# A change to a kernel

A Trainium2 kernel in raw Bass. Each change is traced through the code before it is run; then its result is given, and at the end why.

## The inputs

From the reference program:

~~~python
D_MODEL = 1024
BATCH = 1
SEQ = 512
DEPTH = 2
CHUNK = 64
NORM_EPS = 1e-6
FFN_HALF = 0.5
D_FF = 2816
A_HEAD_DIM = 64
A_WIDTH = D_MODEL // 2
A_HEADS = A_WIDTH // A_HEAD_DIM
W_LORA = 64
A_LORA = 64
G_LORA = 128
GN_EPS = 64e-5
A_PROJ = 3 * A_WIDTH + W_LORA + A_LORA + G_LORA
A_SPLITS = (A_WIDTH, 2 * A_WIDTH, 3 * A_WIDTH, 3 * A_WIDTH + W_LORA,
            3 * A_WIDTH + W_LORA + A_LORA)
B_WIDTH = D_MODEL // 2
B_BLOCKS = 8
B_BLOCK_DIM = B_WIDTH // B_BLOCKS
CONV_WIDTH = 4
LRU_C = 8.0
IN_PROJ = A_PROJ + 2 * B_WIDTH
C_HEAD_DIM = 64
C_HEADS = D_MODEL // C_HEAD_DIM
C_WIDTH = C_HEADS * C_HEAD_DIM
Q_BLOCK = 128
HEAD_DIM = 64
A_GROUPS = 4
A_WIDTH_2 = A_GROUPS * HEAD_DIM
A_CHUNK = 128
B_HEADS = 4
B_WIDTH_2 = B_HEADS * HEAD_DIM
RET_CHUNK = 128
ROPE_BASE = 10000.0
C_HEADS_2 = 8
C_KV_HEADS = 2
C_WIDTH_2 = C_HEADS_2 * HEAD_DIM
C_KV_WIDTH = C_KV_HEADS * HEAD_DIM
CMP_BLOCK = 32
CMP_STRIDE = 16
SEL_BLOCK = 64
N_SEL = 8
WINDOW = 512
CONV_WIDTH_2 = 3
def setup_inputs(seed=0):
    out = dict(first_inputs(seed))
    for name, value in second_inputs(seed + 1).items():
        if name != "x":
            out[name + "_2"] = value
    return out
def setup_inputs(seed=0):
    import zlib
    import numpy as np
    out = dict(_drawn_inputs(seed))
    spreads = {}
    factors = {'l0_k_k': 3.532, 'l0_gate_a_b': 8.0, 'l0_gate_x_b': 8.0}
    for name, (base, spread) in spreads.items():
        noise = np.random.default_rng([zlib.crc32(name.encode()), seed]).standard_normal(out[name].shape)
        drawn = base * np.exp(spread * noise) if base else spread * noise
        out[name] = __import__('jax').numpy.asarray(drawn.astype(out[name].dtype))
    for name, factor in factors.items():
        out[name] = (out[name] * factor).astype(out[name].dtype)
    return out
~~~

## The kernel

This version passes the check below. Parts that the changes do not touch are left out, as marked.

~~~python
import numpy as np
import concourse.bass as bass
from concourse import mybir
from contextlib import ExitStack
F32 = mybir.dt.float32
F32R = mybir.dt.float32r
ALU = mybir.AluOpType
ACT = mybir.ActivationFunctionType
AX = mybir.AxisListType.X
T = 512
D = 1024
DFF = 2816
NF = 22
CH = 8
NRAW = 4
NSPL = 4
ADA_EVERY = 3
N_ADA = 96
ALPHA = 4.0 ** 0.25
def param_columns():
    cols = []
# ... lines 22 to 31 left out
    at, out = 0, {}
# ... lines 33 to 36 left out
PC, NPC = param_columns()
# ... lines 38 to 46 left out
def constants():
# ... lines 48 to 82 left out
    at, where, arr = 0, {}, []
# ... lines 84 to 90 left out
FFN1, MIX0, FFN2, FFN3, MIX1, FFN4, HYB0, CONV0, HYB1, CONV1 = range(10)
NAMES = {FFN1: "l0_ffn1", FFN2: "l0_ffn2", FFN3: "l1_ffn1", FFN4: "l1_ffn2"}
# ... lines 93 to 99 stand in the diff
    def did(self, *events):
        self.count += 1
        for event in events:
            self.table[event] = (self.handle.name, self.count)
        return self.handle
# ... lines 105 to 107 left out
    def wait_ge(self, *events):
        for event in events:
            if not self.table:
                continue
            name, count = self.table[event]
            if self.passed.get(name, 0) < count:
                self.passed[name] = count
                self.engine.wait_ge(self.handles[name], count)
# ... lines 116 to 118 left out
        self.at, self.where, self.former = 0, {}, {}
# ... lines 120 to 131 left out
    def before(self, *name):
        return self.former[name]
# ... lines 134 to 139 left out
PROJ0 = [14, 15, 16, 17, 18, 19, 20, 21, 12, 13, 4, 5, 6, 7, 0, 1, 2, 3, 8, 9, 10, 11]
# ... lines 141 to 146 stand in the diff
def build(nc, a, order, known):
    ctx = ExitStack()
    with ctx:
# ... lines 150 to 157 left out
        def place(name, cols, dt=F32, at=None):
            if at is None:
                at = cur[0]
                cur[0] += -(-cols * 4 // 32) * 32
            return nc.alloc_sbuf_tensor_at(name, [128, cols], dt, offset=at), at
        X, _ = place("X", 8 * T)
        RAW, _ = place("RAW", NRAW * CH * 128)
        SPH, _ = place("SPH", NSPL * CH * 128, F32R)
        SPL, _ = place("SPL", NSPL * CH * 128, F32R)
        HH, h_at = place("HH", 8 * T, F32R)
        HL, _ = place("HL", 8 * T, F32R)
        Yh, _ = place("Yh", 8 * T, at=h_at)
        AH, a_at = place("AH", NF * T, F32R)
        AL, _ = place("AL", NF * T, F32R)
        WK, _ = place("WK", 2 * NF * T, at=a_at)
        SCR, _ = place("SCR", 5 * T)
        ACC, _ = place("ACC", T)
        RS, _ = place("RS", T)
        ADA, _ = place("ADA", 1024)
        PCT, _ = place("PCT", NPC)
# ... lines 178 to 183 stand in the diff
        SCRX = SML[:, 16:48]
        assert cur[0] <= nc.sbuf_usable_end, cur[0] - nc.sbuf_usable_end
        banks = [ctx.enter_context(nc.psum_tensor(f"ps{i}", [128, 512], F32)) for i in range(8)]
        pe_done, act_done = signal("s_tensor_done"), signal("s_scalar_done")
        dve_done, pool_done = signal("s_vector_done"), signal("s_gpsimd_done")
# ... lines 189 to 202 left out
        def hp(k, lo=0, hi=T):
            return HH[:, k * T + lo:k * T + hi], HL[:, k * T + lo:k * T + hi]
        def pc(name, i=0, n=1):
            return PCT[:, PC[name] + i:PC[name] + i + n]
        def xt(k):
            return X[:, k * T:(k + 1) * T]
# ... lines 209 to 214 left out
        def modc(l, o, k, n=1):
            return MOD[:, l * 48 + o * 8 + k:l * 48 + o * 8 + k + n]
        IDENT, MEANM, BD = CST[:, 0:128], CST[:, 128:256], CST[:, 256:384]
        ONE, EPS6, EPS5, EPSG = SML[:, 0:1], SML[:, 1:2], SML[:, 2:3], SML[:, 3:4]
        def item_of(n):
            return n + min(n // 2, N_ADA)
# ... lines 221 to 235 left out
        def hyb_places(s):
# ... lines 237 to 240 left out
            H.update(C1=C1, PERM=C1[:, 0:128], CAUS=C1[:, 128:256], COS=C1[:, 256:768], SIN=C1[:, 768:1280],
# ... lines 242 to 250 left out
                     PT=[WK[:, (29 + 3 * i) * T:(29 + 3 * i) * T + 1280] for i in range(2)],
# ... lines 252 to 257 stand in the diff
            return [("ysc", s - 1, 6), ("ysc", s - 1, 7)] if s else []
        def hyb_done(s):
            return [("nsl", s, 3)]
        ps = Ring([b for b in banks])
        scr = Ring([SCR[:, i * T:(i + 1) * T] for i in range(5)])
# ... lines 263 to 498 left out
        def tensor_program(e):
            w = Waits(e, handles, known)
            tile = [0]
            def begin_chunk(c):
# ... lines 503 to 509 stand in the diff
                    mm.then_inc(pe_done.did(("adamm", b)))
            def blocks(name, k0, c0, n=1):
                c, p = tile[0] // CH, tile[0] % CH
                if p == 0:
                    begin_chunk(c)
                for i in range(n):
                    order.append((name, k0, c0 + 128 * i))
                tile[0] += n
                o = (c % NSPL) * 1024 + p * 128
                used = [("used", c)] if tile[0] % CH == 0 else []
                return SPH[:, o:o + 128 * n], SPL[:, o:o + 128 * n], used
            def wmm(out, block, rhs, start, stop, *done):
                wh, wl, used = blocks(*block)
                e.matmul(out, wh, rhs[0], start=start, stop=False)
                e.matmul(out, wh, rhs[1], start=False, stop=False)
                mm = e.matmul(out, wl, rhs[0], start=False, stop=stop)
                if used or done:
# ... lines 527 to 538 stand in the diff
                    wmm(ps["proj", s, i][:], (wname, k * 128, c0), hp(k), k == 0, k == 7,
                        *([("proj", s, i)] if k == 7 else []))
            def project_tokens(s, grp, n, wname, c0):
                for c in range(4):
                    w.wait_ge(*ps.before("vp", s, grp, c))
                for k in range(8):
                    wh, wl, used = blocks(wname, k * 128, c0, 4)
                    for c in range(4):
                        hh, hl = hp(k, 128 * c, 128 * c + 128)
# ... lines 548 to 576 left out
            def ffn(s):
                n = NAMES[s]
                cols = [c0 + m * 128 for m in range(NF) for c0 in (0, DFF)]
# ... lines 580 to 585 left out
            def conv(s):
                l = (s - CONV0) // 2
                cols = [c0 + m * 128 for m in range(NF) for c0 in (0, DFF)]
# ... lines 589 to 594 left out
            def mix0(s):
                cols = [128 * m for m in PROJ0]
# ... lines 597 to 754 left out
            def mix1(s):
                cols = [128 * m for m in range(16)]
# ... lines 757 to 797 left out
                def values(h):
                    p0, at = 64 * (h % 2), stick["AT"][h % 2]
# ... lines 800 to 815 left out
            def hyb(s):
                l = (s - HYB0) // 2
                wn = f"w_in_2{l}"
                cols = [128 * m for m in range(16)]
# ... lines 820 to 963 left out
                ready = [("sgl", s, 0), ("sgl", s, 1), ("gnl", s, 0), ("gnl", s, 1)] + [("nsl", s, r) for r in range(4)]
# ... lines 965 to 967 left out
            stages = [ffn, mix0, ffn, ffn, mix1, ffn, hyb, conv, hyb, conv]
            for s in range(a["last"] + 1):
                stages[s](s)
        def scalar_program(e):
            w = Waits(e, handles, known)
            halved = [0]
            def halve_to(c):
                while halved[0] <= min(c, a["chunks"] - 1):
                    n = halved[0]
                    w.wait_ge(("raw", item_of(n)), *([("used", n - NSPL)] if n >= NSPL else []))
                    q, r = n % NSPL * 1024, item_of(n) % NRAW * 1024
                    e.activation(SPH[:, q:q + 1024], RAW[:, r:r + 1024], ACT.Copy).then_inc(hi_ready.did(("hi", n)))
                    halved[0] += 1
            def ln_exp_table():
                e.preload_act_table_set("natural_log_exp_and_others")
            def rsqrt_of(src, out, eps, scale, first, second):
                ln_exp_table()
                e.activation(out, src, ACT.Ln, bias=eps, scale=scale).then_inc(act_done.did(first))
                w.wait_ge(first)
                e.activation(out, out, ACT.Exp, scale=-0.5).then_inc(act_done.did(second))
            def rsqrt_of_x(s, *free):
                w.wait_ge(("xsum", s), *free)
# ... lines 990 to 996 stand in the diff
                        w.wait_ge(("out", s, 0), ("xsum", s), *([("rcolp",)] if s == MIX1 else []))
                        e.activation(ACC[:], ps["out", s, 0][:], ACT.Square).then_inc(act_done.did(("ysq", s, 0)))
                    else:
                        w.wait_ge(("out", s, m), *scr.before("yq", s, m))
                        e.activation(scr["yq", s, m], ps["out", s, m][:], ACT.Square).then_inc(
                            act_done.did(("ysq", s, m)))
            def rsqrt_of_y(s, *free):
                w.wait_ge(("ysum", s), *free)
                rsqrt_of(ps["ysum", s][:], RS[:], EPS6, 1.0, ("yln", s), ("yrs", s))
            def next_tile(s, k, free):
                if s > a["last"]:
                    return
                hi, lo = hp(k)
                if s in GAINS:
                    w.wait_ge(("x", s, k), free)
                    e.activation(hi, xt(k), ACT.Copy, scale=pc(GAINS[s], k)).then_inc(act_done.did(("hh", s, k)))
                    if k == 0:
                        w.wait_ge(*([("ysum", s - 1)] if s else []))
                        e.activation(ACC[:], xt(0), ACT.Square).then_inc(act_done.did(("xsq", s, 0)))
                    else:
                        w.wait_ge(*scr.before("xq", s, k))
                        e.activation(scr["xq", s, k], xt(k), ACT.Square).then_inc(act_done.did(("xsq", s, k)))
# ... lines 1019 to 1037 stand in the diff
                XB, GB = [14, 15, 16, 17], [18, 19, 20, 21]
                M2, Av, IU = [22, 23, 24, 25], [26, 27, 28, 29], [30, 31, 32, 33]
# ... lines 1040 to 1046 stand in the diff
                        for j in range(4):
# ... lines 1048 to 1065 left out
                    else:
                        w.wait_ge(("lam8",), ("iu", j), ("gta", j))
                        e.activation(wk(M2[j]), wk(Av[j]), ACT.Tanh, scale=s2[:, j:j + 1],
                                     bias=s2[:, j:j + 1]).then_inc(act_done.did(("gt2", j)))
                        e.activation(wk(Av[j]), wk(Av[j]), ACT.Exp, scale=s1[:, j:j + 1],
                                     bias=s1[:, j:j + 1]).then_inc(act_done.did(("a_", j)))
# ... lines 1072 to 1078 stand in the diff
                        e.activation(s2, s2, ACT.Exp).then_inc(act_done.did(("lam_exp",)))
                        w.wait_ge(("lam_exp",))
                        e.activation(s2, s2, ACT.Ln, bias=ONE).then_inc(act_done.did(("lam_ln",)))
                    if i >= 8:
                        m = PROJ0[i]
                        w.wait_ge(("pe0", i), ("om",), *ah_free(s))
                        e.activation(wk(unit[m]), scr["pc0", i], ACT.Copy, scale=om[:, m:m + 1]).then_inc(
# ... lines 1086 to 1164 left out
                for j, seg in skewed(4, 3):
# ... lines 1166 to 1169 left out
                    elif seg == 2:
                        w.wait_ge(("fvar", j))
                        rsqrt_of(ps["fvar", j][:], q, EPSG, 1.0 / 64, ("fln", j), ("frs", j))
                        w.wait_ge(("fo", j))
# ... lines 1174 to 1189 stand in the diff
                        w.wait_ge(("vp", s, half, c), ("rcol",), *ah_free(s))
                        e.activation(wk(16 + 2 * c, 2)[:, 512 * half:512 * half + 512], ps["vp", s, half, c][:], ACT.Copy,
                                     scale=rcol[:, c:c + 1]).then_inc(act_done.did(("v", half, c)))
# ... lines 1193 to 1228 left out
                def values(h):
                    if h % 2:
                        w.wait_ge(("val", h), ("vp", s, 1, 3))
                        e.activation(hp(h // 2)[0], ps["ob", h // 2][:], ACT.Copy).then_inc(
                            act_done.did(("ah1", h // 2)))
                scores(0)
                for h in range(16):
                    weights(h)
                    if h < 15:
                        scores(h + 1)
# ... lines 1239 to 1250 stand in the diff
                    e.activation(Y[:, m * T:(m + 1) * T], ps["out", s, m][:], ACT.Copy, scale=modc(l, o, m)).then_inc(
                        act_done.did(("y0", s, m)))
            def layer_norm(s, gname, bname, *free):
                Y = Yh if s in (CONV0, CONV1) else Ya
                for k in range(8):
                    w.wait_ge(("yc", s, k), *scr.before("yq", s, k))
                    e.activation(scr["yq", s, k], Y[:, k * T:(k + 1) * T], ACT.Square).then_inc(
                        act_done.did(("ysq", s, k, "made")))
# ... lines 1259 to 1273 stand in the diff
                        e.activation(g, ps["proj", s, i][:], ACT.Identity, scale=pc(cwn, 88 + mt),
# ... lines 1275 to 1280 left out
                scaled_out(s, l, 5, ("proj", s, 2 * NF - 1))
                layer_norm(s, f"ln2_g_2{l}", f"ln2_b_2{l}", *rs_free(s))
            def hyb(s):
                l = (s - HYB0) // 2
# ... lines 1285 to 1291 stand in the diff
                        e.activation(wk(i), ps["proj", s, i][:], f, scale=sc).then_inc(act_done.did(("pj", s, i)))
                for grp in range(2):
                    halve_to(BASE[s] + 16 + 4 * grp + 3 + AHEAD)
# ... lines 1295 to 1359 left out
                for n in range(16):
# ... lines 1361 to 1367 left out
                    if n % 4 == 3:
                        w.wait_ge(("sval", s, n))
                        e.activation(hp(4 + r)[0], ps["so", s, r][:], ACT.Copy).then_inc(act_done.did(("nsh", s, r)))
                scaled_out(s, l, 2, *hyb_done(s))
                layer_norm(s, f"ln1_g_2{l}", f"ln1_b_2{l}", *rs_free(s))
            w.wait_ge(("pc",), ("boot_pool",))
            cs = pc("c_2", 0, 8)
# ... lines 1375 to 1382 stand in the diff
                stages[s](s)
# ... lines 1384 to 1389 stand in the diff
                r = item_of_ada(i) % NRAW * 1024
# ... lines 1391 to 1418 stand in the diff
                if s in GAINS:
                    w.wait_ge(("hh", s, k))
# ... lines 1421 to 1457 stand in the diff
                        dve_done.did(("gate", s, m)))
                    w.wait_ge(("proj", s, 2 * m + 1), *scr.before("u", s, m))
                    e.tensor_tensor(u, ps["proj", s, 2 * m + 1][:], RS[:], ALU.mult).then_inc(
# ... lines 1461 to 1467 left out
            def mix0(s):
# ... lines 1469 to 1507 left out
                def lru_iu(j):
                    xc = wk(IU[j])
                    w.wait_ge(("gtx", j), ("conv", j))
# ... lines 1511 to 1517 stand in the diff
                        e.tensor_tensor(wk((XB + GB)[i]), ps["proj", s, i][:], RS[:], ALU.mult).then_inc(
                            dve_done.did(("pe0", i)))
                    else:
                        c, u = scr["pc0", i], wk(unit[m])
                        w.wait_ge(("proj", s, i), *scr.before("pc0", i))
                        e.tensor_tensor(c, ps["proj", s, i][:], RS[:], ALU.mult).then_inc(dve_done.did(("pe0", i)))
# ... lines 1524 to 1625 left out
                        e.tensor_tensor(v4(MX["T", hf]), v4(ps["nt", c, hf][:]), bc4(IDENT), ALU.add).then_inc(
                            dve_done.did(("t", c, hf, 0)))
# ... lines 1628 to 1632 left out
                                e.tensor_tensor(MX["T", hf], MX["T", hf], ps["dt", c, hf, lv][:], ALU.add).then_inc(
                                    dve_done.did(("t", c, hf, lv)))
# ... lines 1635 to 1660 left out
                for j, seg in skewed(4, 3):
# ... lines 1662 to 1666 left out
                    elif seg == 2:
# ... lines 1668 to 1676 left out
                        hi, lo = hp(j)
                        w.wait_ge(("mh", j), ("fo", j))
                        e.tensor_tensor(lo, y, hi.bitcast(F32), ALU.subtract).then_inc(dve_done.did(("ml", j)))
                copies_of_out(s)
# ... lines 1681 to 1687 stand in the diff
                halve_to(BASE[s] + 23 + AHEAD)
# ... lines 1689 to 1727 left out
                postnorm(s, "l1_mix_post_g")
# ... lines 1729 to 1738 stand in the diff
                    y = Y[:, k * T:(k + 1) * T]
# ... lines 1740 to 1759 stand in the diff
                        e.scalar_tensor_tensor(g[:, 1:T], b[:, 0:T - 1], pc(cwn, 44 + mt), g[:, 1:T], ALU.mult,
# ... lines 1761 to 1770 left out
                layer_norm(s)
            def hyb(s):
                l = (s - HYB0) // 2
                H = hyb_places(s)
# ... lines 1775 to 1781 stand in the diff
                for grp in range(2):
                    halve_to(BASE[s] + 16 + 4 * grp + 3 + AHEAD)
# ... lines 1784 to 1802 left out
                def blocks(kv, src):
                    for hf in range(2):
                        pos = H["pos" + kv][:, 16 * hf:16 * hf + 16].rearrange("p (i o) -> p i o",
                                                                             o=1).broadcast_to([128, 16, 31])
                        x = wk(src)[:, 16 * hf:16 * hf + 496].rearrange("p (j i) -> p i j", i=16)
                        w.wait_ge(("sm2", s), *([("kcp", s)] if kv == "v" else []))
                        b = e.tensor_tensor(H["Gv"][:, 16 * hf:16 * hf + 16, :], x, pos, ALU.add)
                    b.then_inc(dve_done.did(("cblk", s, kv)))
# ... lines 1811 to 1960 left out
                layer_norm(s)
            def mods_ready():
# ... lines 1963 to 1968 stand in the diff
                g = pc(n + "_post_g", 0, 8)
                h = e.tensor_scalar(g, g, 0.5, None, ALU.mult)
# ... lines 1971 to 1978 stand in the diff
                if s == FFN4:
                    w.wait_ge(("mod", 11))
                    mods_ready()
                stages[s](s)
        def gpsimd_program(e):
            w = Waits(e, handles, known)
# ... lines 1985 to 2023 stand in the diff
                e.memset(RM, 1.0).then_inc(pool_done.did(("rm1",)))
                w.wait_ge(("rm1",))
                e.memset(RM.rearrange("p (c t) -> p c t", c=4)[:, :, 0:1], 0.0).then_inc(pool_done.did(("rm",)))
                w.wait_ge(("prep_dd",))
                e.memset(S, 0.0).then_inc(pool_done.did(("state", 0)))
# ... lines 2029 to 2050 left out
                    inverse(0, i)
# ... lines 2052 to 2058 stand in the diff
                    q = 256 if kt == 3 else 0
# ... lines 2060 to 2063 left out
                def end_tile(h, kt):
                    w.wait_ge(("zl", h, kt))
                    cut(zy(h, kt)).then_inc(pool_done.did(("zcut", h, kt)))
# ... lines 2067 to 2081 left out
                def weights(h):
                    for kt in range(3, -1, -1):
                        n, o = 512 - 128 * kt, off[kt]
                        w.wait_ge(("att", h, kt))
                        cut(stick["AT"][h % 2][:, o:o + n]).then_inc(pool_done.did(("cut", h, kt)))
                scores(0)
                for h in range(16):
# ... lines 2089 to 2095 stand in the diff
                e.memset(H["KC"], 0.0).then_inc(pool_done.did(("kc0", s)))
# ... lines 2097 to 2109 stand in the diff
            def load_to(j):
                while items[0] <= j:
                    i = items[0]
                    is_ada = i % 3 == 2 and i // 3 < N_ADA
                    n = i // 3 if is_ada else i - min((i + 1) // 3, N_ADA)
                    items[0] += 1
                    if not is_ada and n >= a["chunks"]:
                        continue
                    if i >= NRAW:
                        f = i - NRAW
                        if f % 3 == 2 and f // 3 < N_ADA:
                            w.wait_ge(("ada", f // 3))
                        else:
                            w.wait_ge(("lo", f - min((f + 1) // 3, N_ADA)))
                    r = i % NRAW
                    e.dma_start(RAW[:, r * 1024:(r + 1) * 1024], a["wa"][n] if is_ada else a["ws"][n]).then_inc(
                        landing(raw_landed[r], ("raw", i)), 16)
# ... lines 2127 to 2129 left out
            for k in range(8):
                e.dma_start(xt(k), a["x"][:, k * T:(k + 1) * T]).then_inc(landing(x_landed[k], ("x", 0, k)), 16)
                if k < 3:
                    load_to(k)
            e.dma_start(CST[:], consts(["ident", "mean", "bd"])).then_inc(landing(cst_landed, ("cst",)), 16)
            for s in range(a["last"] + 1):
                if s == MIX0:
# ... lines 2137 to 2143 stand in the diff
                elif s == MIX1:
# ... lines 2145 to 2148 left out
                elif s in (HYB0, HYB1):
                    ahead(s)
                    H = hyb_places(s)
                    w.wait_ge(*ah_free(s), ("sufl",) if s == HYB0 else ("tables2", HYB0))
                    e.dma_start(WK[:, 23 * T:23 * T + NSM2], a["sm2"][(s - HYB0) // 2]).then_inc(
# ... lines 2154 to 2206 left out
def small_arrays(inputs):
    pc = np.zeros((128, NPC), np.float32)
# ... lines 2209 to 2223 left out
    for l in range(2):
        def at(n):
# ... lines 2226 to 2261 left out
    pc, sm1, sm2 = small_arrays(inputs)
# ... lines 2263 to 2272 left out
~~~

## The check

Each version is built for the chip and then run in the instruction-level simulator with its race detector on. The run must end, and the outputs must be finite and agree with the reference within bounds. A version can fail by a data race, a semaphore race, a deadlock, NaN or inf, wrong values, a read of memory that it has not written, or a refusal by the build. The simulator fills memory that was never written with NaN and refuses most reads of bytes that still belong to an earlier tile.

## Change 1, to the kernel above

~~~diff
--- before.py
+++ after.py
@@ -93,7 +93,7 @@
 CHUNKS = [66, 30, 66, 66, 32, 66, 32, 66, 32, 66]
 BASE = [sum(CHUNKS[:s]) for s in range(10)]
 N_CHUNKS = sum(CHUNKS)
-AHEAD = 2
+AHEAD = 4
 class Signal:
     def __init__(self, handle, table):
         self.handle, self.table, self.count = handle, table, 0
@@ -141,6 +141,8 @@
 STEPS_INV, STEPS_CHUNK = 14, 7
 GAINS = {FFN1: "l0_ffn1_pre_g", MIX0: "l0_mix_pre_g", FFN2: "l0_ffn2_pre_g", FFN3: "l1_ffn1_pre_g",
          MIX1: "l1_mix_pre_g", FFN4: "l1_ffn2_pre_g"}
+LN_NEXT = {HYB0: ("ln1_g_20", "ln1_b_20", 0, 3), CONV0: ("ln2_g_20", "ln2_b_20", 1, 0),
+           HYB1: ("ln1_g_21", "ln1_b_21", 1, 3)}
 CHUNKS_OUT = [22, 8, 22, 22, 8, 22, 8, 22, 8, 22]
 HYB_STEPS = [("gn", 0), ("soft", 0, 0), ("cv", 0), ("gn", 1), ("soft", 1, 0), ("cv", 1), ("soft", 0, 1), ("cv", 2),
              ("gn", 2), ("cv", 3), ("soft", 1, 1)]
@@ -178,6 +180,7 @@
         CST, _ = place("CST", 3 * 128)
         MOD, _ = place("MOD", 96)
         SML, _ = place("SML", 48)
+        LNM, _ = place("LNM", 48)
         Ya, _ = place("Ya", 8 * T, at=a_at)
         YLa, _ = place("YLa", 4 * T, at=h_at)
         YLb, _ = place("YLb", 4 * T, at=h_at + 8 * T * 4)
@@ -252,6 +255,11 @@
                      ST=[wk(4)[:, 16 * i:16 * i + 16] for i in range(3)], CA=AH[:, 5 * T:5 * T + 128],
                      IR=AH[:, 5 * T + 128:5 * T + 256])
             return H
+        def ahead_of(s, i):
+            return BASE[s] + max(8, i + AHEAD)
+        boot_halves = [0, 0, 1, 2, 2, 3, 4, 5]
+        def ahead_of_out(s, m):
+            return BASE[s] + CHUNKS[s] - 1 + min(AHEAD + -((7 - m) * CHUNKS_OUT[s] // 8) - 1, AHEAD - 1)
         def ah_free(s):
             return [] if s == 0 else [("x", s, 7)] if s - 1 in (MIX0, MIX1, HYB0, HYB1) else [("out", s - 1, 7)]
         def rs_free(s):
@@ -503,7 +511,7 @@
                 w.wait_ge(("lo", c))
                 if c % 16 == 14 and c < 2 * N_ADA:
                     b = c // 16
-                    w.wait_ge(("ada", c // 2), *ps.before("adamm", b))
+                    w.wait_ge(("ada", 8 * b + 7), *ps.before("adamm", b))
                     for m in range(8):
                         mm = e.matmul(ps["adamm", b][:, m:m + 1], ADA[:, m * 128:(m + 1) * 128], ONE, start=True,
                                       stop=True)
@@ -527,12 +535,21 @@
                     mm.then_inc(pe_done.did(*used, *done))
             def project_first(s, wname, cols):
                 for k in range(8):
+                    hh, hl = hp(k)
+                    halves = []
+                    w.wait_ge(("hh", s, k))
                     for i in range(6):
                         if k == 0:
                             w.wait_ge(*ps.before("proj", s, i))
-                        w.wait_ge(("hl", s, k))
-                        wmm(ps["proj", s, i][:], (wname, k * 128, cols[i]), hp(k), k == 0, k == 7,
-                            *([("proj", s, i)] if k == 7 else []))
+                        wh, wl, used = blocks(wname, k * 128, cols[i])
+                        halves.append((wh, used))
+                        e.matmul(ps["proj", s, i][:], wh, hh, start=k == 0, stop=False)
+                        e.matmul(ps["proj", s, i][:], wl, hh, start=False, stop=False)
+                    w.wait_ge(("hl", s, k))
+                    for i, (wh, used) in enumerate(halves):
+                        mm = e.matmul(ps["proj", s, i][:], wh, hl, start=False, stop=k == 7)
+                        if used or k == 7:
+                            mm.then_inc(pe_done.did(*used, *([("proj", s, i)] if k == 7 else [])))
             def project(s, i, wname, c0):
                 w.wait_ge(*ps.before("proj", s, i))
                 for k in range(8):
@@ -990,7 +1007,7 @@
                 rsqrt_of(ps["xsum", s][:], RS[:], EPS6, 1.0, ("xln", s), ("rs", s))
             def squares_of_out(s):
                 for m in range(8):
-                    halve_to(BASE[s] + CHUNKS[s] - 1 + AHEAD - (7 - m) * CHUNKS_OUT[s] // 8)
+                    halve_to(ahead_of_out(s, m))
                     if m == 7:
                         ln_exp_table()
                     if m == 0:
@@ -1019,19 +1036,22 @@
                 else:
                     w.wait_ge(("hx", s, k), free)
                     e.activation(hi, scr["hx", s, k], ACT.Copy).then_inc(act_done.did(("hh", s, k)))
+            def next_tiles(s):
+                for k in range(8):
+                    next_tile(s, k, ("out", s - 1, 7))
+                    if k % 2:
+                        halve_to(BASE[s] + 3 + k // 2)
             def ffn(s):
-                halve_to(BASE[s] + 5 + AHEAD)
                 rsqrt_of_x(s, *rs_free(s))
                 for m in range(NF):
-                    halve_to(BASE[s] + max(5, 2 * m + 1) + AHEAD)
+                    halve_to(ahead_of(s, 2 * m + 1))
                     w.wait_ge(("gate", s, m))
                     e.activation(scr["g", s, m], scr["g", s, m], ACT.Silu).then_inc(act_done.did(("silu", s, m)))
                     w.wait_ge(("prod", s, m), *ah_free(s))
                     e.activation(ah(m), scr["g", s, m], ACT.Copy).then_inc(act_done.did(("ah", s, m)))
                 squares_of_out(s)
                 rsqrt_of_y(s, ("up", s, NF - 1))
-                for k in range(8):
-                    next_tile(s + 1, k, ("out", s, 7))
+                next_tiles(s + 1)
             def mix0(s):
                 om = SCRX
                 s1, s2 = om[:, 16:20], om[:, 20:24]
@@ -1040,7 +1060,6 @@
                 R, LO, GLO = [0, 1, 2, 3], 12, 13
                 unit = {12: 12, 13: 13, **{4 + j: 4 + j for j in range(4)}, **{j: j for j in range(4)},
                         **{8 + j: 8 + j for j in range(4)}}
-                halve_to(BASE[s] + 5 + AHEAD)
                 rsqrt_of_x(s, *rs_free(s))
                 def lru(j, seg):
                     if j == "scan":
@@ -1072,7 +1091,7 @@
                         w.wait_ge(("a_", j), *scr.before("gq", j))
                         e.activation(scr["gq", j], wk(Av[j]), ACT.Square).then_inc(act_done.did(("a2", j)))
                 for i in range(22):
-                    halve_to(BASE[s] + max(5, i) + AHEAD)
+                    halve_to(ahead_of(s, i))
                     if i == 7:
                         w.wait_ge(("lam_min",))
                         ln_exp_table()
@@ -1174,16 +1193,14 @@
                         e.activation(hp(j)[0], wk(R[j]), ACT.Copy).then_inc(act_done.did(("mh", j)))
                 squares_of_out(s)
                 rsqrt_of_y(s, ("pw0", 21))
-                for k in range(8):
-                    next_tile(s + 1, k, ("out", s, 7))
+                next_tiles(s + 1)
             def mix1(s):
-                halve_to(BASE[s] + 5 + AHEAD)
                 rsqrt_of_x(s, *rs_free(s))
                 w.wait_ge(("rcolp",))
                 rcol = SCRX[:, 0:4]
                 rsqrt_of(ps["rcolp",][:, 0:4], rcol, EPS6, 1.0, ("rcln",), ("rcol",))
                 for i in range(6, 16):
-                    halve_to(BASE[s] + i + AHEAD)
+                    halve_to(ahead_of(s, i))
                 for half in range(2):
                     halve_to(BASE[s] + 16 + 4 * half + 3 + AHEAD)
                     for c in range(4):
@@ -1239,12 +1256,11 @@
                     values(h)
                 squares_of_out(s)
                 rsqrt_of_y(s, ("qk", 15))
-                for k in range(8):
-                    next_tile(s + 1, k, ("out", s, 7))
+                next_tiles(s + 1)
             def scaled_out(s, l, o, *free):
                 Y = Yh if s in (CONV0, CONV1) else Ya
                 for m in range(8):
-                    halve_to(BASE[s] + CHUNKS[s] - 1 + AHEAD - (7 - m) * CHUNKS_OUT[s] // 8)
+                    halve_to(ahead_of_out(s, m))
                     if m == 7:
                         ln_exp_table()
                     w.wait_ge(("out", s, m), ("mods",), *free)
@@ -1259,15 +1275,17 @@
                 w.wait_ge(("yvar", s), *free)
                 rsqrt_of(ps["yvar", s][:], RS[:], EPS5, 1.0, ("yln", s), ("yrs", s))
                 for k in range(8):
+                    next_tile(s + 1, k, ("out", s, 7))
                     w.wait_ge(("ysc", s, k))
                     e.activation(xt(k), Y[:, k * T:(k + 1) * T], ACT.Identity, scale=pc(gname, k),
                                  bias=pc(bname, k)).then_inc(act_done.did(("x", s + 1, k)))
-                    next_tile(s + 1, k, ("out", s, 7))
+                    if k % 2 and s < a["last"]:
+                        halve_to(BASE[s + 1] + 3 + k // 2)
             def conv(s):
                 l = (s - CONV0) // 2
                 cwn, cbn = f"conv_w_2{l}", f"conv_b_2{l}"
                 for m in range(NF):
-                    halve_to(BASE[s] + max(5, 2 * m + 1) + AHEAD)
+                    halve_to(ahead_of(s, 2 * m + 1))
                     for i, mt, nm in ((2 * m, m, "g"), (2 * m + 1, NF + m, "u")):
                         g = scr[nm, s, m]
                         w.wait_ge(("proj", s, i), *scr.before(nm, s, m))
@@ -1285,7 +1303,7 @@
                 H = hyb_places(s)
                 U, QB, GB, QC = [0, 1], [2, 3], [6, 7], [8, 9, 10, 11]
                 for i in range(16):
-                    halve_to(BASE[s] + max(5, i) + AHEAD)
+                    halve_to(ahead_of(s, i))
                     if i in U or i in GB or i in QC:
                         f, sc = (ACT.Gelu_apprx_tanh, 1.0) if i in U else (ACT.Silu, 1.0) if i in GB else (ACT.Copy, 0.125)
                         w.wait_ge(("proj", s, i), *ah_free(s))
@@ -1375,8 +1393,7 @@
             e.activation(cs, cs, ACT.Silu).then_inc(act_done.did(("cond",)))
             for k in range(8):
                 next_tile(FFN1, k, ("boot_pool",))
-                if k in (0, 3):
-                    halve_to(k // 3)
+                halve_to(boot_halves[k])
             w.wait_ge(("cst",))
             stages = [ffn, mix0, ffn, ffn, mix1, ffn, hyb, conv, hyb, conv]
             for s in range(a["last"] + 1):
@@ -1384,6 +1401,11 @@
         def vector_program(e):
             w = Waits(e, handles, known)
             halved = [0]
+            def mods(b):
+                l, o = b // 6, b % 6
+                w.wait_ge(("adamm", b))
+                e.tensor_tensor(MOD[:, b * 8:b * 8 + 8], ps["adamm", b][:, 0:8], pc(f"b_ada_2{l}", 8 * o, 8),
+                                ALU.add).then_inc(dve_done.did(("mod", b)))
             def ada(i):
                 b, k = i // 8, i % 8
                 c = pc("c_2", k)
@@ -1391,28 +1413,31 @@
                 raw = RAW[:, r:r + 1024]
                 w.wait_ge(("raw", item_of_ada(i)))
                 if k == 0:
-                    w.wait_ge(("cond",), *([("adamm", b - 1)] if b else []))
+                    if b:
+                        mods(b - 1)
+                    w.wait_ge(("cond",))
                     e.tensor_scalar(ADA[:], raw, c, None, ALU.mult).then_inc(dve_done.did(("ada", i)))
                 else:
                     w.wait_ge(("ada", i - 1))
                     e.scalar_tensor_tensor(ADA[:], raw, c, ADA[:], ALU.mult, ALU.add).then_inc(
                         dve_done.did(("ada", i)))
-                if k == 7:
-                    l, o = b // 6, b % 6
-                    w.wait_ge(("adamm", b))
-                    e.tensor_tensor(MOD[:, b * 8:b * 8 + 8], ps["adamm", b][:, 0:8], pc(f"b_ada_2{l}", 8 * o, 8),
-                                    ALU.add).then_inc(dve_done.did(("mod", b)))
             def halve_to(c):
                 while halved[0] <= min(c, a["chunks"] - 1):
                     n = halved[0]
                     if n % 2 == 0 and 0 < n <= 2 * N_ADA:
                         ada(n // 2 - 1)
+                    if n == 2 * N_ADA + 2:
+                        mods(N_ADA // 8 - 1)
                     w.wait_ge(("hi", n))
                     q, r = n % NSPL * 1024, item_of(n) % NRAW * 1024
                     e.tensor_tensor(SPL[:, q:q + 1024], RAW[:, r:r + 1024], SPH[:, q:q + 1024].bitcast(F32),
                                     ALU.subtract).then_inc(lo_ready.did(("lo", n)))
                     halved[0] += 1
-            def next_tile(s, k):
+            def add_square(s, k):
+                if s <= a["last"] and s in GAINS and k:
+                    w.wait_ge(("xsq", s, k), *([("xacc", s, k - 1)] if k > 1 else []))
+                    e.tensor_tensor(ACC[:], ACC[:], scr["xq", s, k], ALU.add).then_inc(dve_done.did(("xacc", s, k)))
+            def next_tile(s, k, after_hx=None):
                 if s > a["last"]:
                     return
                 hi, lo = hp(k)
@@ -1421,37 +1446,52 @@
                     e.scalar_tensor_tensor(lo, xt(k), pc(GAINS[s], k), hi.bitcast(F32), ALU.mult,
                                            ALU.subtract).then_inc(dve_done.did(("hl", s, k)))
                 else:
-                    l, o = (s - HYB0) // 2, 0 if s in (HYB0, HYB1) else 3
                     t = scr["hx", s, k]
-                    w.wait_ge(("x", s, k), ("mods",), *scr.before("hx", s, k))
-                    e.tensor_scalar(t, xt(k), modc(l, o + 1, k), modc(l, o, k), ALU.mult, ALU.add).then_inc(
-                        dve_done.did(("hx", s, k)))
+                    if s == HYB0:
+                        w.wait_ge(("x", s, k), ("mods",), *scr.before("hx", s, k))
+                        x, g, b = xt(k), modc(0, 1, k), modc(0, 0, k)
+                    else:
+                        at = 16 * (s - 1 - HYB0)
+                        w.wait_ge(("ysc", s - 1, k), ("mods",), *scr.before("hx", s, k))
+                        x = (Yh if s == HYB1 else Ya)[:, k * T:(k + 1) * T]
+                        g, b = LNM[:, at + k:at + k + 1], LNM[:, at + 8 + k:at + 9 + k]
+                    e.tensor_scalar(t, x, g, b, ALU.mult, ALU.add).then_inc(dve_done.did(("hx", s, k)))
+                    if after_hx:
+                        after_hx()
                     w.wait_ge(("hh", s, k))
                     e.tensor_tensor(lo, t, hi.bitcast(F32), ALU.subtract).then_inc(dve_done.did(("hl", s, k)))
             def copies_of_out(s, *free):
                 Y = Yh if s in NAMES else Ya
                 for m in range(8):
-                    halve_to(BASE[s] + CHUNKS[s] - 1 + AHEAD - (7 - m) * CHUNKS_OUT[s] // 8)
+                    halve_to(ahead_of_out(s, m))
                     w.wait_ge(("ysq", s, m), *free)
+                    if 0 < m < 7:
+                        w.wait_ge(*([("yacc", s, m - 1)] if m > 1 else []))
+                        e.tensor_tensor(ACC[:], ACC[:], scr["yq", s, m], ALU.add).then_inc(
+                            dve_done.did(("yacc", s, m)))
                     e.tensor_copy(Y[:, m * T:(m + 1) * T], ps["out", s, m][:]).then_inc(dve_done.did(("y", s, m)))
             def postnorm(s, gname):
                 Y = Yh if s in NAMES else Ya
                 def scale(k):
-                    if k % 2 == 0:
-                        y = Y[:, k * T:(k + 1) * T]
-                        w.wait_ge(("yrs", s), ("y", s, k))
-                        e.tensor_tensor(y, y, RS[:], ALU.mult).then_inc(dve_done.did(("ysc", s, k)))
+                    y = Y[:, k * T:(k + 1) * T]
+                    w.wait_ge(("yrs", s), ("y", s, k))
+                    e.tensor_tensor(y, y, RS[:], ALU.mult).then_inc(dve_done.did(("ysc", s, k)))
                 scale(0)
                 for k in range(8):
                     w.wait_ge(("ysc", s, k))
                     e.scalar_tensor_tensor(xt(k), Y[:, k * T:(k + 1) * T], pc(gname, k), xt(k), ALU.mult,
                                            ALU.add).then_inc(dve_done.did(("x", s + 1, k)))
-                    if k + 2 < 8:
-                        scale(k + 2)
+                    if k < 7:
+                        scale(k + 1)
+                    if k:
+                        add_square(s + 1, k - 1)
                     next_tile(s + 1, k)
+                    if k % 2 and s < a["last"]:
+                        halve_to(BASE[s + 1] + 3 + k // 2)
+                add_square(s + 1, 7)
             def ffn(s):
                 for m in range(NF):
-                    halve_to(BASE[s] + max(5, 2 * m + 1) + AHEAD)
+                    halve_to(ahead_of(s, 2 * m + 1))
                     g, u = scr["g", s, m], scr["u", s, m]
                     w.wait_ge(("proj", s, 2 * m), ("rs", s), *scr.before("g", s, m))
                     e.tensor_tensor(g, ps["proj", s, 2 * m][:], RS[:], ALU.mult).then_inc(
@@ -1511,7 +1551,7 @@
                     e.scalar_tensor_tensor(xc, wk(M2[j]), 1.0, xc, ALU.add, ALU.mult).then_inc(
                         dve_done.did(("iu", j)))
                 for i in range(22):
-                    halve_to(BASE[s] + max(5, i) + AHEAD)
+                    halve_to(ahead_of(s, i))
                     m = PROJ0[i]
                     if i < 8:
                         w.wait_ge(("proj", s, i), ("rs", s), *ah_free(s))
@@ -1681,7 +1721,7 @@
                 postnorm(s, "l0_mix_post_g")
             def mix1(s):
                 for i in range(16):
-                    halve_to(BASE[s] + max(5, i) + AHEAD)
+                    halve_to(ahead_of(s, i))
                     w.wait_ge(("proj", s, i), ("rs", s), *ah_free(s))
                     e.scalar_tensor_tensor(wk(i), ps["proj", s, i][:], 0.125 if i < 8 else 1.0, RS[:], ALU.mult,
                                            ALU.mult).then_inc(dve_done.did(("qk", i)))
@@ -1729,10 +1769,17 @@
             def residual_out(s):
                 Y = Yh if s in (CONV0, CONV1) else Ya
                 for m in range(8):
-                    halve_to(BASE[s] + CHUNKS[s] - 1 + AHEAD - (7 - m) * CHUNKS_OUT[s] // 8)
+                    halve_to(ahead_of_out(s, m))
                     y = Y[:, m * T:(m + 1) * T]
                     w.wait_ge(("y0", s, m))
                     e.scalar_tensor_tensor(y, xt(m), ALPHA, y, ALU.mult, ALU.add).then_inc(dve_done.did(("y", s, m)))
+                    w.wait_ge(("y", s, m))
+                    if m == 0:
+                        w.wait_ge(("ysum", s - 1), *([("xsum", s - 1)] if s - 1 in GAINS else []))
+                        e.tensor_copy(ACC[:], y).then_inc(dve_done.did(("yacc", s, 0)))
+                    elif m < 7:
+                        w.wait_ge(("yacc", s, m - 1))
+                        e.tensor_tensor(ACC[:], ACC[:], y, ALU.add).then_inc(dve_done.did(("yacc", s, m)))
             def layer_norm(s):
                 Y = Yh if s in (CONV0, CONV1) else Ya
                 for k in range(8):
@@ -1740,20 +1787,23 @@
                     w.wait_ge(("ysum", s), ("y", s, k), *([("yacc", s, k)] if k < 7 else []))
                     e.tensor_tensor(y, y, ps["ysum", s][:], ALU.subtract).then_inc(dve_done.did(("yc", s, k)))
                 def scale(k):
-                    if k % 2 == 0:
+                    if k < 8:
                         y = Y[:, k * T:(k + 1) * T]
                         w.wait_ge(("yrs", s), ("ysq", s, k, "made"))
                         e.tensor_tensor(y, y, RS[:], ALU.mult).then_inc(dve_done.did(("ysc", s, k)))
                 scale(0)
                 for k in range(8):
-                    if k + 2 < 8:
-                        scale(k + 2)
-                    next_tile(s + 1, k)
+                    if s == a["last"]:
+                        scale(k + 1)
+                        continue
+                    next_tile(s + 1, k, lambda: scale(k + 1))
+                    if k % 2:
+                        halve_to(BASE[s + 1] + 3 + k // 2)
             def conv(s):
                 l = (s - CONV0) // 2
                 cwn = f"conv_w_2{l}"
                 for m in range(NF):
-                    halve_to(BASE[s] + max(5, 2 * m + 1) + AHEAD)
+                    halve_to(ahead_of(s, 2 * m + 1))
                     for i, mt, nm in ((2 * m, m, "g"), (2 * m + 1, NF + m, "u")):
                         g, b = scr[nm, s, m], ps["proj", s, i]
                         w.wait_ge(("c0", s, i))
@@ -1775,7 +1825,7 @@
                 U, QB, KB, GB, QC = [0, 1], [2, 3], [4, 5], [6, 7], [8, 9, 10, 11]
                 VAB, VSW, VA, M, VV = H["VAB"], H["VSW"], H["VA"], H["M"], H["VV"]
                 for i in range(16):
-                    halve_to(BASE[s] + max(5, i) + AHEAD)
+                    halve_to(ahead_of(s, i))
                     if i in (2, 3, 4, 5, 12, 13, 14, 15):
                         w.wait_ge(("proj", s, i), *ah_free(s))
                         e.tensor_copy(wk(i), ps["proj", s, i][:]).then_inc(dve_done.did(("pj", s, i)))
@@ -1963,6 +2013,17 @@
                 for l in range(2):
                     for o in (1, 4):
                         m = e.tensor_scalar(modc(l, o, 0, 8), modc(l, o, 0, 8), 1.0, None, ALU.add)
+                m.then_inc(dve_done.did(("mods0",)))
+                w.wait_ge(("mods0",))
+                for s, (g, b, l, o) in LN_NEXT.items():
+                    at = 16 * (s - HYB0)
+                    m = e.tensor_tensor(LNM[:, at:at + 8], pc(g, 0, 8), modc(l, o + 1, 0, 8), ALU.mult)
+                    n = e.tensor_tensor(LNM[:, at + 8:at + 16], pc(b, 0, 8), modc(l, o + 1, 0, 8), ALU.mult)
+                n.then_inc(dve_done.did(("lnm0",)))
+                w.wait_ge(("lnm0",))
+                for s, (g, b, l, o) in LN_NEXT.items():
+                    at = 16 * (s - HYB0) + 8
+                    m = e.tensor_tensor(LNM[:, at:at + 8], LNM[:, at:at + 8], modc(l, o, 0, 8), ALU.add)
                 m.then_inc(dve_done.did(("mods",)))
             w.wait_ge(("pc",), ("boot_pool",))
             for n in NAMES.values():
@@ -1971,8 +2032,10 @@
             h.then_inc(dve_done.did(("halved_g",)))
             for k in range(8):
                 next_tile(FFN1, k)
-                if k in (0, 3):
-                    halve_to(k // 3)
+                if k > 1:
+                    add_square(FFN1, k - 1)
+                halve_to(boot_halves[k])
+            add_square(FFN1, 7)
             w.wait_ge(("cst",), ("halved_g",))
             stages = [ffn, mix0, ffn, ffn, mix1, ffn, hyb, conv, hyb, conv]
             for s in range(a["last"] + 1):
@@ -1985,39 +2048,6 @@
             for i, v in enumerate((1.0, 1e-6, 1e-5, 64e-5)):
                 m = e.memset(SML[:, i:i + 1], v)
             m.then_inc(pool_done.did(("boot_pool",)))
-            def squares_of_x(s):
-                if s > a["last"] or s not in GAINS:
-                    return
-                for k in range(1, 8):
-                    w.wait_ge(("xsq", s, k), *([("xacc", s, k - 1)] if k > 1 else []))
-                    e.tensor_tensor(ACC[:], ACC[:], scr["xq", s, k], ALU.add).then_inc(pool_done.did(("xacc", s, k)))
-            def odd_scales(s, ready):
-                Y = Yh if s in NAMES or s in (CONV0, CONV1) else Ya
-                for k in (1, 3, 5, 7):
-                    y = Y[:, k * T:(k + 1) * T]
-                    w.wait_ge(("yrs", s), ready(k))
-                    e.tensor_tensor(y, y, RS[:], ALU.mult).then_inc(pool_done.did(("ysc", s, k)))
-                    if s + 1 <= a["last"] and s + 1 in GAINS:
-                        for k in ((1, 2) if k == 5 else (3, 4, 5, 6, 7) if k == 7 else ()):
-                            w.wait_ge(("xsq", s + 1, k), *([("xacc", s + 1, k - 1)] if k > 1 else []))
-                            e.tensor_tensor(ACC[:], ACC[:], scr["xq", s + 1, k], ALU.add).then_inc(
-                                pool_done.did(("xacc", s + 1, k)))
-            def postnorm(s):
-                for m in range(1, 7):
-                    w.wait_ge(("ysq", s, m), *([("yacc", s, m - 1)] if m > 1 else []))
-                    e.tensor_tensor(ACC[:], ACC[:], scr["yq", s, m], ALU.add).then_inc(pool_done.did(("yacc", s, m)))
-                odd_scales(s, lambda k: ("y", s, k))
-            def layer_norm(s):
-                Y = Yh if s in (CONV0, CONV1) else Ya
-                for m in range(7):
-                    y = Y[:, m * T:(m + 1) * T]
-                    if m == 0:
-                        w.wait_ge(("y", s, m), ("ysum", s - 1), *([("xsum", s - 1)] if s - 1 in GAINS else []))
-                        e.tensor_copy(ACC[:], y).then_inc(pool_done.did(("yacc", s, 0)))
-                    else:
-                        w.wait_ge(("y", s, m), ("yacc", s, m - 1))
-                        e.tensor_tensor(ACC[:], ACC[:], y, ALU.add).then_inc(pool_done.did(("yacc", s, m)))
-                odd_scales(s, lambda k: ("ysq", s, k, "made"))
             def mix0(s):
                 RM, S, MX, LV = rwkv["RM"], rwkv["S"], rwkv["MX"], rwkv["LV"]
                 w.wait_ge(("proj", s, 21))
@@ -2052,7 +2082,6 @@
                 for c in range(3):
                     for i in range(STEPS_INV):
                         inverse(c + 1, i)
-                postnorm(s)
             def mix1(s):
                 off = [0, 512, 896, 1152]
                 def zy(h, kt):
@@ -2089,7 +2118,6 @@
                     weights(h)
                     if h < 15:
                         scores(h + 1)
-                postnorm(s)
             def hyb(s):
                 H = hyb_places(s)
                 w.wait_ge(*ah_free(s))
@@ -2097,13 +2125,10 @@
                 w.wait_ge(("sm2", s))
                 e.affine_select(out=H["wsv"], in_=H["wsv"], pattern=[[0, 4], [1, 128]], compare_op=ALU.is_ge, fill=0.0,
                                 base=0, channel_multiplier=-1).then_inc(pool_done.did(("wsm", s)))
-                layer_norm(s)
-            w.wait_ge(("pc",))
-            squares_of_x(FFN1)
             w.wait_ge(("cst",))
-            stages = [postnorm, mix0, postnorm, postnorm, mix1, postnorm, hyb, layer_norm, hyb, layer_norm]
-            for s in range(a["last"] + 1):
-                stages[s](s)
+            for s, stage in ((MIX0, mix0), (MIX1, mix1), (HYB0, hyb), (HYB1, hyb)):
+                if s <= a["last"]:
+                    stage(s)
         def sync_program(e):
             w = Waits(e, handles, known)
             items = [0]
@@ -2137,7 +2162,7 @@
                     ahead(s)
                     w.wait_ge(*ah_free(s))
                     e.dma_start(wk(41, 3), a["sm1"]).then_inc(landing(table_landed, ("sm1",)), 16)
-                    load_to(item_of(BASE[s] + 29 - 8) + NRAW)
+                    load_to(item_of(ahead_of(s, 21)) + NRAW)
                     w.wait_ge(("ml", 7), ("sm1",))
                     e.dma_start(rwkv["LV"], consts(["strict", "incl"] + [f"lv{i}" for i in range(7)])).then_inc(
                         landing(table_landed, ("lv",)), 16)
~~~

### Trace

**Step 1. The diff, hunk by hunk.**
- `AHEAD` goes 2 to 4; `NSPL` stays 4.
- `LN_NEXT` is added, with an SBUF buffer `LNM` of 48 columns.
- `ahead_of` and `ahead_of_out` set new halving limits; `boot_halves` covers the start.
- `begin_chunk` waits `("ada", 8 * b + 7)`.
- `project_first` issues the products with `hh` first, then those with `hl`.
- Scalar: `next_tiles` interleaves `halve_to`. `layer_norm` now calls `next_tile` before the write of `xt(k)`.
- Vector: `mods(b)` is delayed, and `ACC` sums and odd scales arrive from gpsimd. `next_tile` for CONV0, HYB1 and CONV1 reads `Y` with `LNM` instead of `xt`.
- gpsimd loses `postnorm`, `layer_norm` and `squares_of_x`; sync changes one `load_to`.

**Step 2. Space.** `LNM` takes 192 bytes per partition. `NPC` is in left-out lines, so the total cannot be formed. The growth is small.

**Step 3. Split slots.** Does halving four ahead wait on a chunk that the PE cannot finish? Scalar's chunk n waits `("used", n - 4)`. In `ffn`, m=0 reaches BASE+8 and waits for BASE+4, inside `project_first`, whose chunks BASE..BASE+5 are already halved (`next_tiles` reaches BASE+6). At m=10 it reaches BASE+25 and waits used BASE+21, which is projection 21. The PE has its data, and, where no `adamm` bank is planned between, its bank was vacated by projection 13. At m=21 it reaches BASE+47 and waits BASE+43, the last projection. In the out phase m=0 gives 65+3-19=49, waiting 45 inside the first two outputs; m=7 gives 68, waiting 64 inside output 7. No cycle appears.

**Step 4. `project_first`.** Can `used` be signalled before an `hl` product reads its block? Tiles 6k..6k+5 are held over. Chunk 0 ends at k=1, i=1, and its `used` sits on that tile's `hl` matmul, after every earlier one. TensorE matmuls complete in program order by the Trainium skill's TensorE page. The suspicion closes on `if used or k == 7`.

**Step 5. ADA.** c=16b+14 gives c//2=8b+7, the same event. That event comes at vector's n=c+2. For c=14 vector's m=6 reaches 17 after waiting only for projections 10 and 11. For c=62, out m=6 reaches 66 after output 5, which ends in chunk 60. For c=94, mix0's m=5 reaches 96. `mods(b-1)` runs at n=16b+2 and waits on a matmul started at chunk n-4. The last, b=11, runs at n=194. Each can proceed.

**Step 6. `ACC` on vector.** The first `xsq` write waits `("ysum", s - 1)`. `add_square` k=1 waits `("xsq", s, 1)`, which follows xsq 0 on the in-order scalar engine; k=2 and k=7 wait the previous `xacc`. In `residual_out`, m=0 waits `("y", s, m)` and the old readers. The event names `yacc`, `xacc` and `ysc` all keep a producer after the gpsimd blocks go.

**Step 7. `LNM`.** Is the algebra right? x = ysc·g + b, so x·(1+sc)+sh = ysc·g(1+sc) + b(1+sc)+sh. The first loop multiplies after `mods0`, the second adds the shift after `lnm0`. Offsets: CONV0 reads 16·0, HYB1 16·1, CONV1 16·2, matching HYB0, CONV0 and HYB1 in `LN_NEXT`. `Yh if s == HYB1 else Ya` names the preceding stage's `Y`. These values hold.

**Step 8. The new order in scalar's `layer_norm`.** Does writing `hi` before reading `Y` touch the same bytes? The printed lines are:

`next_tile(s + 1, k, ("out", s, 7))`
`w.wait_ge(("ysc", s, k))`
`e.activation(xt(k), Y[:, k * T:(k + 1) * T], ACT.Identity, ...)`

For s=HYB0, `Y` is `Ya` at `a_at`, while `hp(k)` is in `HH` at `h_at`. They are disjoint, and `ah_free` waits `("x", s, 7)` before that area is refilled.

For s=CONV0, `Y = Yh`, from `place("Yh", 8 * T, at=h_at)`. `HH` was placed at that same `h_at`, both with 4-byte elements. `hp(k)[0]` is `HH[:, k*T:(k+1)*T]`, so slice k of `HH` and slice k of `Yh` are the same 2048 bytes per partition.

**Step 9. By hand for CONV0 to HYB1.** At k=0, vector writes `("ysc", CONV0, 0)` in `Yh` slice 0, reads it into `scr["hx", HYB1, 0]` and signals `hx`. Scalar waits `hx`, then writes `hi`, which is slice 0 of `HH`, signalling `("hh", HYB1, 0)`. Its next wait is `("ysc", CONV0, 0)`, met before `hx` was. Then its `Identity` activation reads `Yh` slice 0. At k=3 the bytes are 6144 to 8191 for both; at k=7, 14336 to 16383. No `halve_to` stands between write and read in any trip. Before the change the `xt(k)` activation came first and then the `hh` write, so the alias was harmless.

**Step 10. Is the write ordered with the read?** Both are scalar instructions, and the read has no wait on `("hh", s + 1, k)`. Issue order gives no ordering of a read after a write: the Trainium skill's VectorE page measures same-engine reads after writes as stale without a semaphore, a ScalarE case included. This kernel also waits between its own dependent pairs, as in `w.wait_ge(first)` inside `rsqrt_of`. The pair is therefore an unordered access to the same bytes. Even were it ordered, `xt(k)` would be formed from the modulated `hh` instead of the normalised `ysc`, and the HYB1 residual would be wrong.

**Step 11. Remaining places.** At boot, k=6 reaches chunk 4 and waits used 0, which needs only tiles k=0 and 1; k=7 reaches 5 and needs k up to 2. Sync's load to `item_of(BASE+25)+4` needs `lo` BASE+25, which vector reaches at i=21. In `layer_norm`, k=7 reaches BASE+6 and waits used BASE+2, which needs k up to 3. The PE's placement of `rcolp` in mix1 is left out, and so is the ring plan.

**Step 12. Weighing.** The certain fault is at CONV0: scalar overwrites `Yh` slice k through `HH` and reads it back with no wait between. Earlier stages trace clean in the printed lines. The race detector should report this pair when it is met, before any comparison of outputs; wrong values are the second outcome if same-engine pairs are taken as ordered. The forecast is a data race.

Verdict before the run: it fails with a data race (chance of passing: 4 in 100).

### Result

The version failed with a data race.

~~~text
RaceCondition: Single-core race (core 0)
READ(Yh_55) without proper synchronization with prior op WRITE(HH_53) which is Activation instruction #1511, but this READ is only synchronized with Activation instructions through #1510.
Prior Instruction I-26086 : ACT Activation wait:S[s_vector_done]>=1722 out=[dt.float32r@HH_53_set:[[4096, 128], [1, 512]]] in=[dt.float32@SCR_59_set+1536:[[2560, 128], [1, 512]], 0, 1, 0] func=ActivationFunctionType.Copy  update:S[s_scalar_done]++1
Current Instruction I-26087 : ACT Activation out=[dt.float32@X_49_set:[[4096, 128], [1, 512]]] in=[dt.float32@Yh_55_set:[[4096, 128], [1, 512]], dt.float32@PCT_63_set+254:[[698, 128], [1, 1]], dt.float32@PCT_63_set+246:[[698, 128], [1, 1]], 0] func=ActivationFunctionType.Identity  update:S[s_scalar_done]++1
~~~

## Trying a fix

Steps 8 to 10 found this. The prior instruction #1511, at s_vector_done>=1722, writes HH_53 slice 0; the current Identity reads Yh_55 slice 0, synchronized only through #1510. The read must precede that overwrite where Y is Yh; a wait would only order wrong values.

~~~diff
--- before.py
+++ after.py
@@ -1276,8 +1276,11 @@
                 rsqrt_of(ps["yvar", s][:], RS[:], EPS5, 1.0, ("yln", s), ("yrs", s))
                 for k in range(8):
-                    next_tile(s + 1, k, ("out", s, 7))
+                    if Y is not Yh:
+                        next_tile(s + 1, k, ("out", s, 7))
                     w.wait_ge(("ysc", s, k))
                     e.activation(xt(k), Y[:, k * T:(k + 1) * T], ACT.Identity, scale=pc(gname, k),
                                  bias=pc(bname, k)).then_inc(act_done.did(("x", s + 1, k)))
+                    if Y is Yh:
+                        next_tile(s + 1, k, ("out", s, 7))
                     if k % 2 and s < a["last"]:
                         halve_to(BASE[s + 1] + 3 + k // 2)
~~~

At CONV0 the Identity takes Yh slice k before scalar waits for hx and overwrites it through HH. Vector's own read ends before hx. Read before write on one engine already occurs unguarded in gt2 and a_. Vector needs only ysc for hx, so no cycle forms. HYB0 and HYB1 keep the early tile. Space is unchanged; a hidden fault in HYB1 or CONV1, or in the left-out ring plan, is the remaining risk, judged small. Chance of passing: 88 in 100.

The patched version failed with a data race.

~~~text
RaceCondition: Single-core race (core 0)
WRITE(HH_53) without proper synchronization with prior op READ(Yh_55) which is Activation instruction #1511, but this WRITE is only synchronized with Activation instructions through #1510.
Prior Instruction I-26086 : ACT Activation wait:S[s_vector_done]>=1721 out=[dt.float32@X_49_set:[[4096, 128], [1, 512]]] in=[dt.float32@Yh_55_set:[[4096, 128], [1, 512]], dt.float32@PCT_63_set+254:[[698, 128], [1, 1]], dt.float32@PCT_63_set+246:[[698, 128], [1, 1]], 0] func=ActivationFunctionType.Identity  update:S[s_scalar_done]++1
Current Instruction I-26088 : ACT Activation wait:S[s_vector_done]>=1722 out=[dt.float32r@HH_53_set:[[4096, 128], [1, 512]]] in=[dt.float32@SCR_59_set+1536:[[2560, 128], [1, 512]], 0, 1, 0] func=ActivationFunctionType.Copy  update:S[s_scalar_done]++1
~~~

### A second try, on top of the first

The first cause held, but its patch fell short: the stale read is gone, and the reverse pair now shows. Identity, prior instruction #1511 at s_vector_done>=1721, reads Yh_55 slice 0; the current Copy, at s_vector_done>=1722, writes HH_53 slice 0, synchronized with Activation only through #1510. Formerly hx waited for x, so the hh write was behind the Identity through vector. Change 1 makes hx wait ysc, issued before it, and the line `if Y is Yh:` gave only issue order. The gt2 and a_ pair did not carry over. A repair must supply completion of x before the hh write. A scalar wait on that event suffices and leaves vector's shorter path. HYB0 and HYB1 use Ya, apart from HH.

~~~diff
--- before.py
+++ after.py
@@ -1282,4 +1282,5 @@
                                  bias=pc(bname, k)).then_inc(act_done.did(("x", s + 1, k)))
                     if Y is Yh:
+                        w.wait_ge(("x", s + 1, k))
                         next_tile(s + 1, k, ("out", s, 7))
                     if k % 2 and s < a["last"]:
~~~

The wait covers act_done through the Identity of slice k, so the hh write through HH is ordered after it for all eight k. That Identity needs only ysc, already asked of vector, so no cycle forms, and no space is added. Vector's hx read is covered by the hx wait. HYB0 passed through the same Ya order. What remains is a later fault in HYB1 or CONV1, or one behind the left-out ring plan. Chance of passing: 88 in 100.

The patched version passed the check.

The run confirms that both pairs on the shared slice are now ordered and that the version passes; the patched version was not run on a chip. The patch cures the fault. It gives up the early `next_tile` after CONV0. After CONV1, `if s > a["last"]:` returns from `next_tile`, so the new wait protects nothing there. No run tested the other hunks alone. The first forecast's "Vector needs only ysc for hx" is false: the line also waits for `("mods",)` and `scr.before("hx", s, k)`.

## Why change 1 failed

The rule comes from the two messages. When two accesses on the scalar engine reach the same bytes, here through two tensors, the later one must be synchronized with the earlier one's completion, whether it reads after a write or writes after a read. Issue order alone was refused both ways. A read after a write is given such a wait through one tensor too, at `w.wait_ge(first)` in `rsqrt_of`. A write after a read stands unguarded in `gt2` and `a_`, where `a_` itself reads the same view that it overwrites, in a kernel that passes, so the messages do not extend the rule to that case.

Change 1's order would harm a chip too. The VectorE page of the Trainium skill reports that a Vector read with no semaphore can see only part of the write before it, and that a ScalarE accumulator output is read stale too. Bytes still stale would hold the wanted `ysc`, but every byte already landed is the modulated tile. A wait alone, in change 1's order, would leave `x` wrong (not run). For the first try's order, read and then write on scalar, nothing printed shows harm on a chip. The second wait is shown to be needed only by the check; the wrong values are cured by the first try's order.

The trace in hindsight. The forecast was right. Steps 8 to 10 decided it: the shared `h_at`, the order of write and read, and the missing wait on `("hh", s + 1, k)`. They hold.

Step 3's "its bank was vacated by projection 13" rests on the ring's use in left-out lines, and its output positions rest on the unprinted order of the output blocks. Step 11 itself names the ring plan as unseen.

Step 9 calls the alias harmless before the change because the `xt(k)` activation came first. The first try's run shows that coming first was not enough: the wait of `hx` for `x` also carried the order.

The second fault in step 10, `x` formed from `hh`, is absent from the patched version because there the read precedes the write. That version's pass also shows that, in the simulator, the four-ahead halving, the delayed `mods`, the `LNM` algebra and the vector `ACC` sums meet the check together.

To carry over. When a change moves a write ahead of a read on the same engine, compare the placement offsets of both buffers for every stage that picks a different alias. Then look for a wait in whichever order is chosen, and for the value the read is meant to see.
